# Transformer block: gated linear attention, differential attention, feed-forward network

A Trainium2 kernel in Tile, and a series of changes to it. Each change is traced through the code, then its result is given.

The kernel runs in stages that pass intermediate tensors through DRAM tiles. It first does the modulated normalisation and the q, k and v projections, then chunked gated linear attention, then differential softmax attention per head and block of 512 queries, and finally the output projection and the feed-forward network. Most large products use operands split into a high and a low F32R part and sum three TensorE matmuls in one PSUM group; ScalarE makes the high part and VectorE the low part. In the third stage `softmax` for one block is interleaved with `av_part` for the previous block, which transposes the probabilities and accumulates over 18 key tiles into `po`. Tile pools rotate the SBUF and PSUM slots, and the framework derives all semaphores from the recorded reads and writes, those of DRAM tiles included.

## The inputs

The reference program's inputs, by name, type and shape:

~~~text
x: float32 [1, 2048, 1024]
c: float32 [1, 1024]
ctx: float32 [1, 256, 1024]
c_ctx: float32 [1024]
w_mod: float32 [1, 1024, 6144]
b_mod: float32 [1, 6144]
norm1_g: float32 [1, 1024]
w_in: float32 [1, 1024, 3104]
gla_gate_up: float32 [1, 2, 16, 256]
gla_gate_bias: float32 [1, 2, 256]
gla_norm_g: float32 [1, 128]
diff_q_norm_g: float32 [1, 64]
diff_k_norm_g: float32 [1, 64]
diff_lambda_q: float32 [1, 2, 64]
diff_lambda_k: float32 [1, 2, 64]
diff_norm_g: float32 [1, 128]
w_out: float32 [1, 1024, 1024]
norm2_g: float32 [1, 1024]
w_ffn_in: float32 [1, 1024, 5632]
w_ffn_out: float32 [1, 2816, 1024]
~~~

## The kernel

This version passes the check below. Parts that the changes do not touch are left out, as marked.

~~~python
import math
from contextlib import ExitStack
import numpy as np
import concourse.bass as bass
import concourse.tile as tile
from concourse import mybir
from concourse.masks import make_identity
from concourse._compat import with_exitstack
F32 = mybir.dt.float32
F32R = mybir.dt.float32r
AF = mybir.ActivationFunctionType
ALU = mybir.AluOpType
AX = mybir.AxisListType
PSUM = bass.MemoryType.PSUM
DRAM = bass.MemoryType.DRAM
P = 128
D = 1024
KT = 8
SEQ = 2048
CTX = 256
NK = SEQ + CTX
NG = NK // 256
NT = SEQ // P
HID = 2816
NH = HID // P
EPS = 1e-6
LAM_INIT = 0.8 - 0.6 * math.exp(-0.3 * 0)
GCOLS = 1568
LEVELS = (1, 2, 4, 8, 16, 32, 64)
@with_exitstack
def dit_block(ctx: ExitStack, tc: tile.TileContext, x, c, cx, c_ctx, w_mod, b_mod, norm1_g, w_in, gate_up,
# ... lines 32 to 34 left out
    V, S, T, G = nc.vector, nc.scalar, nc.tensor, nc.gpsimd
    load = nc.sync.dma_start
    store = nc.sync.dma_start
    def loadr(o, i):
        nc.gpsimd.dma_start(o, i)
    def storer(o, i):
        nc.gpsimd.dma_start(o, i)
    const = ctx.enter_context(tc.tile_pool(name="const", bufs=1))
    dram = ctx.enter_context(tc.tile_pool(name="dram", bufs=1, space=DRAM))
    def dtile(name, shape, dt=F32):
        return dram.tile(list(shape), dt, name=name, tag=name)
    def ctile(name, shape, dt=F32):
        return const.tile(list(shape), dt, name=name, tag=name)
    def f(ap):
        return ap.bitcast(F32)
    def mul(o, a, b, eng=None):
        (eng or V).tensor_tensor(out=o, in0=a, in1=b, op=ALU.mult)
    def add(o, a, b, eng=None):
        (eng or V).tensor_tensor(out=o, in0=a, in1=b, op=ALU.add)
    def sub(o, a, b, eng=None):
        (eng or V).tensor_tensor(out=o, in0=a, in1=b, op=ALU.subtract)
    def split(hi, lo, src):
        S.activation(hi, src, AF.Copy)
        sub(lo, src, f(hi))
    def mm3(ps, a, b, start, stop):
        T.matmul(ps, a[0], b[0], start=start, stop=False)
        T.matmul(ps, a[0], b[1], start=False, stop=False)
        T.matmul(ps, a[1], b[0], start=False, stop=stop)
    ident = ctile("ident", [P, P])
    make_identity(nc, ident)
    ones = ctile("ones", [P, P])
    G.memset(ones, 1.0)
# ... lines 67 to 75 left out
    Tall = ctile("Tall", [P, NT + 2, 4])
    sb_d = dtile("sb", [64, 512])
    dgain = ctile("dgain", [P, 1])
    gbias = cols[:, 49:53]
# ... lines 80 to 86 left out
    glagain = ctile("glagain", [P, P])
    gt_d = [dtile("gt1", [P, D]), dtile("gt2", [P, D])]
    hd = [(dtile(f"hdh{g}", [P, KT, 256], F32R), dtile(f"hdl{g}", [P, KT, 256], F32R)) for g in range(NG)]
    rs_d = [dtile(f"rs{t}", [P, 512]) for t in range(NT)]
    qi_d = [dtile(f"qi{t}", [P, 512]) for t in range(NT)]
    oi_d = [dtile(f"oi{t}", [P, 512]) for t in range(NT)]
    su_d = [(dtile(f"sf{t}", [64, 512]), dtile(f"ub{t}", [64, 512])) for t in range(NT)]
    qh_d, ql_d = dtile("qh", [P, 4, SEQ], F32R), dtile("ql", [P, 4, SEQ], F32R)
    kh_d, kl_d = dtile("kh", [P, 4, NK], F32R), dtile("kl", [P, 4, NK], F32R)
    vh_d, vl_d = dtile("vh", [P, NK // P, 512], F32R), dtile("vl", [P, NK // P, 512], F32R)
    md_d = [[dtile(f"md{h}_{t}", [P, P]) for t in range(NT)] for h in range(4)]
    x1_d = [dtile(f"x1_{t}", [P, D]) for t in range(NT)]
    h2_d = [(dtile(f"h2h{g}", [P, KT, 512], F32R), dtile(f"h2l{g}", [P, KT, 512], F32R)) for g in range(2)]
    def rms_rstd(pool, ss, n, width, nm):
        sd = pool.tile([P, width], F32, name=nm + "_sd", tag=nm + "_sd")
        S.activation(sd, ss, AF.Sqrt, bias=eps_t, scale=1.0 / n)
        rs = pool.tile([P, width], F32, name=nm + "_rs", tag=nm + "_rs")
        V.reciprocal(rs, sd)
        return rs
    def modulated(xin, pool, psp, Ac, Bc, hh, hl, nm):
        xn = []
        for t in range(2):
            n_t = pool.tile([P, D], F32, name="xn", tag="xn")
            ss = pool.tile([P, 1], F32, name="ss", tag="ss")
# ... lines 111 to 114 left out
        for kp in range(KT // 2):
            ps = psp.tile([P, 2, 256], F32, name="tp", tag="tp")
            ht = pool.tile([P, 2, 256], F32, name="ht", tag="ht")
            for j in range(2):
                k = 2 * kp + j
                for t in range(2):
                    T.transpose(ps[:, j, t * P:(t + 1) * P], xn[t][:, k * P:(k + 1) * P], ident)
            for j in range(2):
                k = 2 * kp + j
# ... lines 124 to 126 left out
    with ExitStack() as st:
        wsh = st.enter_context(tc.tile_pool(name="s12w", bufs=1))
        hsh = st.enter_context(tc.tile_pool(name="s12h", bufs=2))
        st1 = st.enter_context(ExitStack())
        wp = st1.enter_context(tc.tile_pool(name="s1w", bufs=1))
        wk = st1.enter_context(tc.tile_pool(name="s1k", bufs=2))
        raw = st1.enter_context(tc.tile_pool(name="s1r", bufs=2))
        ps_mm = st1.enter_context(tc.tile_pool(name="s1mm", bufs=4, space=PSUM))
        ps_tp = st1.enter_context(tc.tile_pool(name="s1tp", bufs=2, space=PSUM))
        ps_t4 = st1.enter_context(tc.tile_pool(name="s1t4", bufs=2, space=PSUM))
        rows = wp.tile([69, P], F32, name="rows")
# ... lines 138 to 147 left out
        psr = ps_tp.tile([P, 2, 256], F32, name="tp", tag="tp")
        T.transpose(psr[:, 0, 0:69], rows, ident[0:69, 0:69])
        V.tensor_copy(cols, psr[:, 0, 0:69])
        V.tensor_scalar(out=dgain, in0=cols[:, 48:49], scalar1=1.0 - LAM_INIT, scalar2=None, op0=ALU.mult)
        pmod = [ps_mm.tile([P, 512], F32, name="mm", tag="mm") for _ in range(4)]
        for k in range(KT):
            wm = raw.tile([P, 2 * D], F32, name="wr", tag="wr")
# ... lines 155 to 157 left out
        psc = ps_tp.tile([P, 2, 256], F32, name="tp", tag="tp")
        pscv = psc[:, 0, 0:32].rearrange("p (u k s) -> p u s k", u=2, s=2)
        for j in range(4):
            modr = wk.tile([2, 512], F32, name="w", tag="w")
            V.tensor_copy(modr, pmod[j][0:2, :])
            for i in range(4):
                T.transpose(psc[:, 0, 8 * j + 2 * i:8 * j + 2 * i + 2], modr[:, i * P:(i + 1) * P], ident[0:2, 0:2])
        for s in range(2):
            add(B1[:, s, :], pscv[:, 0, s, :], b1col[:, 0, :])
# ... lines 167 to 172 left out
        lq = wp.tile([P, P], F32, name="lq")
        lk = wp.tile([P, P], F32, name="lk")
# ... lines 175 to 177 left out
        le = wp.tile([P, 2], F32, name="le")
# ... lines 179 to 181 left out
        gq = wp.tile([P, 64], F32, name="gq")
        gk = wp.tile([P, 64], F32, name="gk")
# ... lines 184 to 186 left out
        def load_w(tag, o0, n):
            wh = wsh.tile([P, KT, n], F32R, name=f"wh{tag}", tag=f"wh{tag}")
            wl = wsh.tile([P, KT, n], F32R, name=f"wl{tag}", tag=f"wl{tag}")
            for a in range(0, n, 256):
                m = min(256, n - a)
                w = raw.tile([P, KT, 256], F32, name="wr", tag="wr")
                load(w[:, :, 0:m], w_in[0, :, o0 + a:o0 + a + m].rearrange("(k p) n -> p k n", p=P))
                split(wh[:, :, a:a + m], wl[:, :, a:a + m], w[:, :, 0:m])
            return wh, wl
# ... lines 196 to 199 left out
        def mod_tail(step):
            i, k0 = divmod(step * 4, KT)
            if k0 == 0:
                tail_acc[i] = wk.tile([P, D], F32, name="macc", tag="macc", bufs=1)
            acc = tail_acc[i]
            for k in range(k0, k0 + 4):
                wm = raw.tile([P, D], F32, name="wm", tag="wm")
                load(wm, w_mod[0, k * P:(k + 1) * P, (2 + i) * D:(3 + i) * D])
                if k == 0:
                    V.tensor_scalar(out=acc, in0=wm, scalar1=cols[:, k:k + 1], scalar2=None, op0=ALU.mult)
                else:
                    V.scalar_tensor_tensor(out=acc, in0=wm, scalar=cols[:, k:k + 1], in1=acc, op0=ALU.mult, op1=ALU.add)
            if k0 == 0:
                return
            if i in (0, 3):
                dst = wk.tile([P, D], F32, name="xt", tag="xt")
                load(dst, b_mod[0:1, (2 + i) * D:(3 + i) * D].broadcast_to([P, D]))
                for j in range(2):
                    ps = ps_mm.tile([P, 512], F32, name="mm", tag="mm")
                    T.matmul(ps, ones, acc[:, j * 512:(j + 1) * 512], start=True, stop=True)
                    add(dst[:, j * 512:(j + 1) * 512], ps, dst[:, j * 512:(j + 1) * 512])
                store(gt_d[0 if i == 0 else 1], dst)
            else:
                ps = ps_mm.tile([P, 512], F32, name="mm", tag="mm")
                for k in range(KT):
                    T.matmul(ps[:, k:k + 1], acc[:, k * P:(k + 1) * P], ones[:, 0:1], start=True, stop=True)
                if i == 1:
                    add(B2, ps[:, 0:KT], b2col[:, 0:KT])
                else:
                    add(A2, ps[:, 0:KT], b2col[:, KT:2 * KT])
                    V.scalar_tensor_tensor(out=A2, in0=A2, scalar=1.0, in1=n2g, op0=ALU.add, op1=ALU.mult)
        def build(g):
            s = 1 if g == 0 else 0
            xin = []
            for t in range(2):
                xt = wk.tile([P, D], F32, name="xt", tag="xt")
                load(xt, cx[0, t * P:(t + 1) * P, :] if g == 0 else x[0, ((g - 1) * 2 + t) * P:((g - 1) * 2 + t + 1) * P, :])
                xin.append(xt)
            hh = hsh.tile([P, KT, 256], F32R, name="hh", tag="hh")
            hl = hsh.tile([P, KT, 256], F32R, name="hl", tag="hl")
            modulated(xin, wk, ps_tp, A1[:, s, :], B1[:, s, :], hh, hl, f"m{g}")
            storer(hd[g][0], hh)
            storer(hd[g][1], hl)
            return hh, hl
        def proj_group(g, hh, hl, which):
            for t in range(2):
                tt = 2 * g + t
                lt = tt - 2
                hs = slice(t * P, (t + 1) * P)
                if g > 0:
                    rc = wk.tile([P, 2, 64], F32, name="rc", tag="rc")
                    load(rc[:, 0, :], cosf[lt * P:(lt + 1) * P, :])
                    load(rc[:, 1, :], sinf[lt * P:(lt + 1) * P, :])
                for i in which:
                    ps = ps_mm.tile([P, 512], F32, name="mm", tag="mm")
                    for k in range(KT):
                        mm3(ps, (hh[:, k, hs], hl[:, k, hs]), (wd[i][0][:, k, :], wd[i][1][:, k, :]), k == 0, k == KT - 1)
                    if i == 2:
                        vh = wk.tile([P, 512], F32R, name="th", tag="th")
                        vl = wk.tile([P, 512], F32R, name="tl", tag="tl")
                        split(vh, vl, ps)
                        storer(vh_d[:, tt, :], vh)
                        storer(vl_d[:, tt, :], vl)
                        continue
                    u = wk.tile([P, 8, 64], F32, name="u", tag="u")
                    w = wk.tile([P, 8, 64], F32, name="w", tag="w")
                    uf, wf = (a.rearrange("p e d -> p (e d)") for a in (u, w))
                    S.activation(uf, ps, AF.Square)
                    ss = wk.tile([P, 8], F32, name="ss", tag="ss")
# ... lines 269 to 275 left out
                    else:
                        gc = wk.tile([P, 2, 64], F32, name="gc", tag="gc")
# ... lines 278 to 284 left out
                        r2 = wk.tile([P, 8, 64], F32, name="r2", tag="r2", bufs=1)
# ... lines 286 to 292 left out
                    pt = ps_t4.tile([P, 4, P], F32, name="t4", tag="t4")
                    for h in range(4):
                        T.transpose(pt[:, h, :], wf[:, h * P:(h + 1) * P], ident)
                    th = wk.tile([P, 4, P], F32R, name="th", tag="th")
                    tl = wk.tile([P, 4, P], F32R, name="tl", tag="tl")
                    split(th, tl, pt)
                    if i == 0:
                        storer(qh_d[:, :, lt * P:(lt + 1) * P], th)
                        storer(ql_d[:, :, lt * P:(lt + 1) * P], tl)
                    else:
                        storer(kh_d[:, :, tt * P:(tt + 1) * P], th)
                        storer(kl_d[:, :, tt * P:(tt + 1) * P], tl)
        order = list(reversed(range(NG)))
        tiles = {NG - 1: build(NG - 1)}
# ... lines 307 to 324 left out
        wk = st.enter_context(tc.tile_pool(name="s2k", bufs=2))
        gl = st.enter_context(tc.tile_pool(name="s2g", bufs=2))
        gz = st.enter_context(tc.tile_pool(name="s2z", bufs=1))
        ps_mm = st.enter_context(tc.tile_pool(name="s2mm", bufs=3, space=PSUM))
        ps_z = st.enter_context(tc.tile_pool(name="s2zz", bufs=1, space=PSUM))
        ps_lv = st.enter_context(tc.tile_pool(name="s2lv", bufs=2, space=PSUM))
        ps_gm = st.enter_context(tc.tile_pool(name="s2gm", bufs=2, space=PSUM))
        U8 = mybir.dt.uint8
        msk = gz.tile([P, 7, P], U8, name="msk")
        mskf = wk.tile([P, 7 * P], F32, name="eq", tag="eq")
# ... lines 335 to 337 left out
        for b in LEVELS:
            z = gz.tile([P, 4, P], F32, name=f"kz{b}")
# ... lines 340 to 342 left out
        WG = [(0, 512), (512, 512), (1024, 272), (1296, 272)]
        wg = [wg0, wg1] + [tuple(w[:, :, a:a + 272] for w in wg23) for a in (0, 272)]
        def gproj_group(g):
            eqs, evs, als = [], [], []
            if g < 2:
                hh, hl = tiles[g]
            else:
                hh = hsh.tile([P, KT, 256], F32R, name="hh", tag="hh")
                hl = hsh.tile([P, KT, 256], F32R, name="hl", tag="hl")
                loadr(hh, hd[g][0])
                loadr(hl, hd[g][1])
            for t in range(2):
                tt = g * 2 + t
                lt = tt - 2
                hs = slice(t * P, (t + 1) * P)
                for i, (o0, n) in enumerate(WG):
                    a0 = 256 if (g == 0 and i == 0) else 0
                    if g == 0 and i == 2:
                        continue
                    ps = ps_mm.tile([P, 512], F32, name="mm", tag="mm")
                    for k in range(KT):
                        mm3(ps[:, 0:n - a0], (hh[:, k, hs], hl[:, k, hs]),
                            (wg[i][0][:, k, a0:n], wg[i][1][:, k, a0:n]), k == 0, k == KT - 1)
                    if i == 0:
                        e0 = a0 // 64
                        ev = wk.tile([P, 8, 2, 64], F32, name="eq", tag="eq", bufs=2)
                        eqs.append(ev)
                        S.activation(ev[:, e0:8], ps[:, 0:n - a0].rearrange("p (e d) -> p e d", d=64).unsqueeze(2)
                                     .broadcast_to([P, 8 - e0, 2, 64]), AF.Copy)
                        continue
                    if i == 1:
                        ev = wk.tile([P, 512], F32, name="ev", tag="ev", bufs=4)
                        evs.append(ev)
                        S.activation(ev, ps, AF.Copy)
                        continue
                    rn = 272 if i == 2 else 240
                    if g > 0:
                        rt = wk.tile([P, 272], F32, name="rt", tag="rt")
                        S.activation(rt[:, 0:rn], ps[:, 0:rn], AF.Silu)
                        store(rs_d[lt][:, 0:272] if i == 2 else rs_d[lt][:, 272:512], rt[:, 0:rn])
                    if i == 3:
                        dn = wk.tile([P, 32], F32, name="dn", tag="dn")
                        V.tensor_copy(dn, ps[:, 240:272])
                        dT = wk.tile([32, P], F32, name="dT", tag="dT")
                        pt = ps_z.tile([P, 4, P], F32, name="z", tag="z")
                        T.transpose(pt[0:32, 0, :], dn, ident)
                        V.tensor_copy(dT, pt[0:32, 0, :])
                        al = wk.tile([P, 4, P], F32, name="al", tag="al", bufs=4)
                        zm = wk.tile([P, 4, P], F32, name="zm", tag="zm", bufs=1)
                        pz = ps_z.tile([P, 4, P], F32, name="z", tag="z")
                        for h in range(4):
                            T.matmul(pz[:, h, :], gw[:, h].rearrange("r z d -> r (z d)"), dT, start=True, stop=True)
                            S.activation(al[:, h, :], pz[:, h, :], AF.Abs, bias=gbias[:, h:h + 1])
                            V.tensor_scalar(out=zm[:, h, :], in0=pz[:, h, :], scalar1=gbias[:, h:h + 1], scalar2=0.0,
                                            op0=ALU.add, op1=ALU.min)
                        S.activation(al, al, AF.Exp, scale=-1.0)
                        S.activation(al, al, AF.Ln, bias=one_t)
                        sub(zm, zm, al)
                        S.activation(al, zm, AF.Exp, scale=1.0 / 16.0)
                        als.append(al)
            for t in range(2):
                tok[2 * g + t] = (eqs[t], evs[t], als[t])
        state = {}
        def gla_chunk(tt):
# ... lines 407 to 409 left out
            if lat:
                pq = ps_gm.tile([P, 4, P], F32, name="gm", tag="gm")
                for h in range(4):
                    T.transpose(pq[:, h, :], qk[:, h].rearrange("p r d -> p (r d)"), ident)
                qq = gl.tile([P, 4, P], F32, name="qq", tag="qq")
                V.scalar_tensor_tensor(out=qq, in0=pq, scalar=0.125, in1=Tl, op0=ALU.mult, op1=ALU.mult)
                sd = gl.tile([P, 4, 64], F32, name="sd", tag="sd", bufs=1)
                V.scalar_tensor_tensor(out=sd, in0=qk[:, 0:4, 0, :], scalar=0.25, in1=qk[:, 4:8, 0, :], op0=ALU.mult, op1=ALU.mult)
                s4 = gl.tile([P, 4], F32, name="s4", tag="s4")
                V.tensor_reduce(out=s4, in_=sd, axis=AX.X, op=ALU.add)
                at = gl.tile([P, 4, P], F32, name="at", tag="at")
                G.memset(at, 0.0)
            pk = ps_gm.tile([P, 4, P], F32, name="gm", tag="gm")
            for h in range(4):
                T.transpose(pk[:, h, :], qk[:, 4 + h].rearrange("p r d -> p (r d)"), ident)
            kk = gl.tile([P, 4, P], F32, name="kk", tag="kk")
            S.activation(kk, pk, AF.Copy)
            lo, hi = slice(0, 64), slice(64, 128)
            def halves(t, b, rows_, s_):
                return t[rows_].rearrange("p h (n s b) -> p (h n) s b", s=2, b=b)[:, :, s_, :]
            for li, b in enumerate(LEVELS):
                n = 4 * P // (2 * b)
                Tv = Tl.rearrange("p h (n s) -> p (h n) s", s=2)
                def tb(rows_, s_):
                    return Tv[rows_, :, s_:s_ + 1].broadcast_to([64, n, b])
                if lat:
                    z = kz[li]
                    S.activation(halves(z, b, lo, 0), halves(kk, b, lo, 0), AF.Copy)
                    S.activation(halves(z, b, hi, 1), halves(kk, b, hi, 1), AF.Copy)
                    pl = ps_lv.tile([P, 4, P], F32, name="lv", tag="lv")
                    for h in range(4):
                        T.matmul(pl[:, h, :], z[:, h, :], qq[:, h, :], start=True, stop=True)
                    mb = msk[:, li:li + 1, :].broadcast_to([P, 4, P])
                    V.copy_predicated(at, mb, pl)
                    mul(halves(qq, b, lo, 1), halves(qq, b, lo, 1), tb(lo, 0))
                    mul(halves(qq, b, hi, 0), halves(qq, b, hi, 0), tb(hi, 1))
                mul(halves(kk, b, lo, 0), halves(kk, b, lo, 0), tb(lo, 1))
                mul(halves(kk, b, hi, 1), halves(kk, b, hi, 1), tb(hi, 0))
                if b < 64:
                    Tn = gl.tile([P, 4, P // (2 * b)], F32, name=f"T{2 * b}", tag=f"T{2 * b}", bufs=1)
                    mul(Tn.rearrange("p h n -> p (h n)"), Tv[:, :, 0], Tv[:, :, 1])
                    Tl = Tn
                else:
                    mul(Tall[:, tt, :], Tv[:, :, 0], Tv[:, :, 1])
            pn = ps_gm.tile([P, 4, P], F32, name="gm", tag="gm")
            for h in range(4):
                T.transpose(pn[:, h, :], kk[:, h, :], ident)
            kn = gl.tile([P, 4, P], F32, name="kn", tag="kn", bufs=1)
            S.activation(kn, pn, AF.Copy)
            pu = ps_gm.tile([P, 4, P], F32, name="gm", tag="gm")
            for h in range(4):
                T.matmul(pu[:, h, :], kn[:, h, :], vv[:, h * P:(h + 1) * P], start=True, stop=True)
            if tt == 0:
                S0 = gl.tile([P, 4, P], F32, name="S", tag="S")
                V.tensor_copy(S0, pu)
                state["S"] = S0
            elif tt == 1:
                S1 = gl.tile([P, 4, P], F32, name="S", tag="S")
# ... lines 468 to 471 left out
                Ub = gl.tile([P, 4, P], F32, name="Ub", tag="Ub", bufs=1)
                Sb = gl.tile([P, 4, P], F32, name="oi", tag="oi", bufs=1)
                V.tensor_copy(Ub[hi], pu[hi])
                for h in range(4):
                    V.scalar_tensor_tensor(out=Sb[hi, h, :], in0=Ub[hi, h, :], scalar=Tall[hi, 0, h:h + 1],
                                           in1=S0[hi, h, :], op0=ALU.mult, op1=ALU.add)
                store(sb_d, Sb[hi].rearrange("p h d -> p (h d)"))
                state["S"] = S1
            else:
                S0 = state["S"]
                S1 = gl.tile([P, 4, P], F32, name="S", tag="S")
                store(su_d[lt][0], S0[lo].rearrange("p h d -> p (h d)"))
                for h in range(4):
                    V.scalar_tensor_tensor(out=S1[lo, h, :], in0=S0[lo, h, :], scalar=Tall[lo, tt, h:h + 1],
                                           in1=pu[lo, h, :], op0=ALU.mult, op1=ALU.add)
                Ub = gl.tile([P, 4, P], F32, name="Ub", tag="Ub", bufs=1)
                S.activation(Ub[hi], pu[hi], AF.Copy)
                store(su_d[lt][1], Ub[hi].rearrange("p h d -> p (h d)"))
                state["S"] = S1
                store(qi_d[lt], qq.rearrange("p h t -> p (h t)"))
                po = ps_gm.tile([P, 4, P], F32, name="gm", tag="gm")
                for h in range(4):
                    T.matmul(po[:, h, :], at[:, h, :], vv[:, h * P:(h + 1) * P], start=True, stop=True)
                oi = gl.tile([P, 4, P], F32, name="oi", tag="oi", bufs=1)
                for h in range(4):
                    V.scalar_tensor_tensor(out=oi[:, h, :], in0=vv[:, h * P:(h + 1) * P], scalar=s4[:, h:h + 1],
                                           in1=po[:, h, :], op0=ALU.mult, op1=ALU.add)
                store(oi_d[lt], oi.rearrange("p h d -> p (h d)"))
        gproj_group(0)
        for g in range(NG):
            if g + 1 < NG:
                gproj_group(g + 1)
            for t in range(2):
                gla_chunk(2 * g + t)
    with ExitStack() as st:
        kv = st.enter_context(tc.tile_pool(name="s3kv", bufs=1))
        qp = st.enter_context(tc.tile_pool(name="s3q", bufs=2))
        sp = st.enter_context(tc.tile_pool(name="s3s", bufs=2))
        ap = st.enter_context(tc.tile_pool(name="s3a", bufs=3))
        sm = st.enter_context(tc.tile_pool(name="s3m", bufs=4))
        ps_s = st.enter_context(tc.tile_pool(name="s3ps", bufs=4, space=PSUM))
        ps_t = st.enter_context(tc.tile_pool(name="s3pt", bufs=2, space=PSUM))
        ps_o = st.enter_context(tc.tile_pool(name="s3po", bufs=1, space=PSUM))
        ps_n = st.enter_context(tc.tile_pool(name="s3pn", bufs=1, space=PSUM))
        NKT = NK // P
        CH = [(0, 512), (512, 512), (1024, 512), (1536, 512), (2048, 256)]
        negi = kv.tile([P, P], F32R, name="negi")
        S.activation(negi, ident, AF.Copy, scale=-1.0)
        heads = {}
        def load_head(h):
            k1 = [kv.tile([P, NK], F32R, name=f"k1{c_}", tag=f"k1{c_}", bufs=2) for c_ in range(2)]
            vh = kv.tile([P, NKT, P], F32R, name="vh", tag="vh")
            vl = kv.tile([P, NKT, P], F32R, name="vl", tag="vl")
            for c_ in range(2):
                cs = slice(c_ * 64, (c_ + 1) * 64)
                ns = slice((1 - c_) * 64, (2 - c_) * 64)
                loadr(k1[c_][cs, :], kh_d[cs, h, :])
                loadr(k1[c_][ns, :], kl_d[cs, h, :])
            loadr(vh, vh_d[:, :, h * P:(h + 1) * P])
            loadr(vl, vl_d[:, :, h * P:(h + 1) * P])
            heads[h] = (k1, vh, vl)
        def load_q(h, qb):
            qd = [qp.tile([P, 512], F32R, name=f"qd{c_}", tag=f"qd{c_}") for c_ in range(2)]
            ql = qp.tile([P, 512], F32R, name="ql", tag="ql")
            qs = slice(qb * 512, (qb + 1) * 512)
            for c_ in range(2):
                for r in range(2):
                    loadr(qd[c_][r * 64:(r + 1) * 64, :], qh_d[c_ * 64:(c_ + 1) * 64, h, qs])
            loadr(ql, ql_d[:, h, qs])
            return qd, ql
        def softmax(h, qb, i, q):
            k1 = heads[h][0]
            qd, ql = q
            qs = slice(i * P, (i + 1) * P)
            pr = [sp.tile([P, NK], F32, name="p0", tag="p0", bufs=8), sp.tile([P, NK], F32, name="p1", tag="p1", bufs=2)]
            ls = []
            for c_ in range(2):
                mx = sm.tile([P, 5], F32, name="mx", tag="mx")
                cs = slice(c_ * 64, (c_ + 1) * 64)
                for j, (o0, n) in enumerate(CH):
                    ps = ps_s.tile([P, 512], F32, name="s", tag="s")
                    T.matmul(ps[:, 0:n], qd[c_][:, qs], k1[c_][:, o0:o0 + n], start=True, stop=False)
                    T.matmul(ps[:, 0:n], ql[cs, qs], k1[c_][cs, o0:o0 + n], start=False, stop=True)
                    V.tensor_scalar(out=pr[c_][:, o0:o0 + n], in0=ps[:, 0:n], scalar1=1.0, scalar2=-3.0e38,
                                    op0=ALU.mult, op1=ALU.max, accum_out=mx[:, j:j + 1])
                nm = sm.tile([P, 1], F32, name="nm", tag="nm")
                V.tensor_reduce(out=nm, in_=mx, axis=AX.X, op=ALU.max, negate=True)
                l = l0all[:, qb * 4 + i, h:h + 1] if c_ == 0 else sm.tile([P, 1], F32, name="l1", tag="l1")
                S.activation(pr[c_], pr[c_], AF.Exp, bias=nm, accum_out=l)
                ls.append(l)
            r1 = sm.tile([P, 1], F32, name="r1", tag="r1")
            V.reciprocal(r1, ls[1])
            cf = sm.tile([P, 1], F32, name="cf", tag="cf")
# ... lines 565 to 567 left out
        def av_part(h, qb, a, kts, po):
            vh, vl = heads[h][1:3]
            for kt in kts:
                pt = ps_t.tile([P, 4, P], F32, name="t", tag="t")
                for i in range(4):
                    T.transpose(pt[:, i, :], a[i][:, kt * P:(kt + 1) * P], ident)
                ah = ap.tile([P, 512], F32R, name="ah", tag="ah")
                al = ap.tile([P, 512], F32R, name="al", tag="al")
                ptf = pt.rearrange("p i q -> p (i q)")
                if True:
                    split(ah, al, ptf)
                else:
                    S.activation(ah, ptf, AF.Copy)
                    T.matmul(ptf, negi, ah, start=False, stop=True, skip_group_check=True)
                    S.activation(al, ptf, AF.Copy)
                T.matmul(po, vh[:, kt, :], ah, start=kt == 0, stop=False)
                T.matmul(po, vl[:, kt, :], ah, start=False, stop=False)
                T.matmul(po, vh[:, kt, :], al, start=False, stop=kt == NKT - 1)
        def av_end(h, qb, po):
            ot = ap.tile([P, 512], F32, name="ot", tag="ot", bufs=1)
            S.activation(ot, po, AF.Copy)
            pn = ps_n.tile([P, 4, P], F32, name="n", tag="n")
            for i in range(4):
                T.transpose(pn[:, i, :], ot[:, i * P:(i + 1) * P], ident)
            on = ap.tile([P, 4, P], F32, name="on", tag="on", bufs=1)
            S.activation(on, pn, AF.Copy)
            for i in range(4):
                store(md_d[h][qb * 4 + i], on[:, i, :])
        prev = None
        blocks = [(h, qb) for h in range(4) for qb in range(4)]
        cuts = [0, 5, 9, 14, 18]
        for blk in blocks + [None]:
# ... lines 600 to 605 left out
            if prev is not None:
                po = ps_o.tile([P, 512], F32, name="o", tag="o")
            for i in range(4):
                if blk is not None:
                    a.append(softmax(h, qb, i, q))
                if prev is not None:
                    av_part(prev[0], prev[1], prev[2], range(cuts[i], cuts[i + 1]), po)
            if prev is not None:
                av_end(prev[0], prev[1], po)
            prev = (h, qb, a) if blk is not None else None
    with ExitStack() as st:
        h2p = st.enter_context(tc.tile_pool(name="s45h", bufs=1))
        st1 = st.enter_context(ExitStack())
        wp = st1.enter_context(tc.tile_pool(name="s4w", bufs=1))
        wk = st1.enter_context(tc.tile_pool(name="s4k", bufs=2))
        ps_mm = st1.enter_context(tc.tile_pool(name="s4mm", bufs=3, space=PSUM))
        ps_tp = st1.enter_context(tc.tile_pool(name="s4tp", bufs=3, space=PSUM))
        gt1 = wk.tile([P, D], F32, name="xn", tag="xn")
        load(gt1, gt_d[0])
        gl = st1.enter_context(tc.tile_pool(name="s4g", bufs=2))
        ps_gm = st1.enter_context(tc.tile_pool(name="s4gm", bufs=2, space=PSUM))
        state = {}
        wh = wp.tile([P, KT, D], F32R, name="woh")
        wl = wp.tile([P, KT, D], F32R, name="wol")
        for k in range(KT):
            w = wk.tile([P, D], F32, name="mx", tag="mx")
# ... lines 632 to 634 left out
        def gla_out(lt, mixt):
            lo, hi = slice(0, 64), slice(64, 128)
            St = gl.tile([P, 4, P], F32, name="S", tag="S")
# ... lines 638 to 640 left out
            else:
                Ub = gl.tile([P, 4, P], F32, name="Ub", tag="Ub", bufs=1)
# ... lines 643 to 647 left out
            qi = gl.tile([P, 4, P], F32, name="qq", tag="qq", bufs=1)
            load(qi.rearrange("p h t -> p (h t)"), qi_d[lt])
            oi = gl.tile([P, 4, P], F32, name="kk", tag="kk", bufs=1)
            load(oi.rearrange("p h d -> p (h d)"), oi_d[lt])
            rt = gl.tile([P, 512], F32, name="vv", tag="vv", bufs=1)
            load(rt, rs_d[lt])
            po = ps_gm.tile([P, 4, P], F32, name="gm", tag="gm")
# ... lines 655 to 657 left out
            sq = gl.tile([P, 4, P], F32, name="at", tag="at", bufs=1)
            S.activation(sq, oi, AF.Square)
            ss = gl.tile([P, 4], F32, name="gss", tag="gss")
# ... lines 661 to 666 left out
        def prep(lt):
            mx = wk.tile([P, D], F32, name="mx", tag="mx")
# ... lines 669 to 671 left out
            xt = wk.tile([P, D], F32, name="xt", tag="xt")
            load(xt, x[0, lt * P:(lt + 1) * P, :])
            sq = wk.tile([P, P], F32, name="sq", tag="sq")
            ss = wk.tile([P, 4], F32, name="ss4", tag="ss4")
            l2 = wk.tile([P, 4], F32, name="l2", tag="l2")
# ... lines 677 to 681 left out
            sd = wk.tile([P, 4], F32, name="sd4", tag="sd4")
            S.activation(sd, ss, AF.Sqrt, scale=1.0 / P)
            rs = wk.tile([P, 4], F32, name="rs4", tag="rs4")
# ... lines 685 to 688 left out
            mh = wk.tile([P, KT, P], F32R, name="mh", tag="mh")
            ml = wk.tile([P, KT, P], F32R, name="ml", tag="ml")
            for u in range(2):
                pt = ps_tp.tile([P, 4, P], F32, name="tp", tag="tp")
# ... lines 693 to 702 left out
        def main(lt, mh, ml, xt):
            x1 = wk.tile([P, D], F32, name="x1", tag="x1", bufs=3)
            for j in range(2):
                ps = ps_mm.tile([P, 512], F32, name="mm", tag="mm")
                js = slice(j * 512, (j + 1) * 512)
                for k in range(KT):
                    mm3(ps, (mh[:, k, :], ml[:, k, :]), (wh[:, k, js], wl[:, k, js]), k == 0, k == KT - 1)
                add(x1[:, js], ps, xt[:, js])
            store(x1_d[lt], x1)
            return x1
        def mod2(g, x1s):
            b, o0 = (g % 4) // 2, (g % 2) * 256
            if g % 2:
                h2[b] = [h2p.tile([P, KT, 512], F32R, name=f"h2_{b}_{u}", tag=f"h2_{b}_{u}") for u in range(2)]
            hh, hl = (t_[:, :, o0:o0 + 256] for t_ in h2[b])
            modulated(x1s, wk, ps_tp, A2, B2, hh, hl, f"f{g}")
            if g >= 4 and g % 2 == 0:
                for u in range(2):
                    storer(h2_d[b][u], h2[b][u])
# ... lines 722 to 736 left out
        hp_ = st.enter_context(tc.tile_pool(name="s5h", bufs=1))
        raw = st.enter_context(tc.tile_pool(name="s5r", bufs=2))
        wp = st.enter_context(tc.tile_pool(name="s5w", bufs=2))
        wk = st.enter_context(tc.tile_pool(name="s5k", bufs=2))
        ps_g = st.enter_context(tc.tile_pool(name="s5g", bufs=2, space=PSUM))
        ps_o = st.enter_context(tc.tile_pool(name="s5o", bufs=4, space=PSUM))
        gt2 = hp_.tile([P, D], F32, name="gt2")
        load(gt2, gt_d[1])
        for half in (0, 1):
            acc = []
            if half == 1:
                h2 = [[h2p.tile([P, KT, 512], F32R, name=f"h2_{b}_{u}", tag=f"h2_{b}_{u}") for u in range(2)]
# ... lines 749 to 752 left out
            for t in range(8):
                a = hp_.tile([P, D], F32, name=f"acc{t}", tag=f"acc{t}")
# ... lines 755 to 757 left out
            for j in range(NH):
                w = raw.tile([P, KT, 2, P], F32, name="wi", tag="wi")
                for u in range(2):
                    load(w[:, :, u, :], w_fi[0, :, u * HID + j * P:u * HID + (j + 1) * P].rearrange("(k p) n -> p k n", p=P))
                wih = wp.tile([P, KT, 2, P], F32R, name="wih", tag="wih")
                wil = wp.tile([P, KT, 2, P], F32R, name="wil", tag="wil")
                split(wih, wil, w)
                wo = raw.tile([P, D], F32, name="wo", tag="wo", bufs=1)
                load(wo, w_fo[0, j * P:(j + 1) * P, :])
                mul(wo, wo, gt2)
                woh = wp.tile([P, D], F32R, name="woh", tag="woh", bufs=3)
                wol = wp.tile([P, D], F32R, name="wol", tag="wol", bufs=3)
                split(woh, wol, wo)
                act = []
                for b in range(2):
                    pg = ps_g.tile([P, 512], F32, name="g", tag="g")
                    pu = ps_g.tile([P, 512], F32, name="u", tag="u")
# ... lines 775 to 778 left out
                    gt = wk.tile([P, 512], F32, name="gt", tag="gt")
                    S.activation(gt, pg, AF.Silu)
                    mul(gt, pu, gt)
                    ah = wk.tile([P, 512], F32R, name="ah", tag="ah", bufs=5)
                    al = wk.tile([P, 512], F32R, name="al", tag="al", bufs=5)
# ... lines 784 to 786 left out
                if len(pend) == 2:
                    for t in range(8):
                        b, ts_ = t // 4, slice((t % 4) * P, (t % 4 + 1) * P)
                        for jj in range(2):
                            js = slice(jj * 512, (jj + 1) * 512)
                            ps = ps_o.tile([P, 512], F32, name="o", tag="o")
# ... lines 793 to 799 left out
_INS = ["x", "c", "ctx", "c_ctx", "w_mod", "b_mod", "norm1_g", "w_in", "gla_gate_up", "gla_gate_bias", "gla_norm_g",
        "diff_q_norm_g", "diff_k_norm_g", "diff_lambda_q", "diff_lambda_k", "diff_norm_g", "w_out", "norm2_g",
        "w_ffn_in", "w_ffn_out"]
def _constants():
    t = np.arange(SEQ)
    row = (t // 64).astype(np.float32)
    col = (t % 64).astype(np.float32)
    inv = np.float32(10000.0) ** (-np.arange(16, dtype=np.float32) / np.float32(16))
    ang = np.stack([row[:, None] * inv, col[:, None] * inv], axis=1).astype(np.float32)
    cos, sin = np.cos(ang), np.sin(ang)
    cosf = np.stack([cos, cos], axis=2).reshape(SEQ, 64).astype(np.float32)
    sinf = np.stack([-sin, sin], axis=2).reshape(SEQ, 64).astype(np.float32)
    i = np.arange(P)
    lmask = np.stack([((i[:, None] // b) ^ 1) == (i[None, :] // b) for b in LEVELS], axis=1).astype(np.float32)
    return {"cosf": cosf, "sinf": sinf, "lmask": np.ascontiguousarray(lmask)}
def kernel(**inputs):
# ... lines 816 to 819 left out
    for name in _INS:
        a = np.ascontiguousarray(inputs[name])
        arrays[f"in_{name}"] = a
        args.append(nc.dram_tensor(f"in_{name}", a.shape, mybir.dt.from_np(a.dtype), kind="ExternalInput").ap())
    for name, a in _constants().items():
        arrays[f"const_{name}"] = a
        args.append(nc.dram_tensor(f"const_{name}", a.shape, mybir.dt.from_np(a.dtype), kind="ExternalInput").ap())
    res = nc.dram_tensor("res", (1, SEQ, D), F32, kind="ExternalOutput").ap()
# ... lines 828 to 832 left out
~~~

## The check

Each version is built for the chip and then run in the instruction-level simulator with its race detector on. The run must end, and the outputs must be finite and agree with the reference within bounds. A version can fail by a data race (a PSUM bank conflict among them), a semaphore race, a deadlock, NaN or inf, wrong values, a read of memory that it has not written, or a refusal by the build. The simulator fills memory that was never written with NaN and refuses most reads of bytes that still belong to an earlier tile. Tile gives a tile its slot at its first write; tiles of one tag take their slots in the order in which the code first writes them, while other ready work may be reordered; a deadlock over slots is found when the kernel is built.

## Change 1, to the kernel above

~~~diff
--- before.py
+++ after.py
@@ -93,7 +93,8 @@
     su_d = [(dtile(f"sf{t}", [64, 512]), dtile(f"ub{t}", [64, 512])) for t in range(NT)]
     qh_d, ql_d = dtile("qh", [P, 4, SEQ], F32R), dtile("ql", [P, 4, SEQ], F32R)
     kh_d, kl_d = dtile("kh", [P, 4, NK], F32R), dtile("kl", [P, 4, NK], F32R)
-    vh_d, vl_d = dtile("vh", [P, NK // P, 512], F32R), dtile("vl", [P, NK // P, 512], F32R)
+    vh_d, vl_d = dtile("vh", [P, NK // P // 3, 512], F32R), dtile("vl", [P, NK // P // 3, 512], F32R)
+    vf_d = dtile("vf", [P, NK // P // 3, 2, 512])
     md_d = [[dtile(f"md{h}_{t}", [P, P]) for t in range(NT)] for h in range(4)]
     x1_d = [dtile(f"x1_{t}", [P, D]) for t in range(NT)]
     h2_d = [(dtile(f"h2h{g}", [P, KT, 512], F32R), dtile(f"h2l{g}", [P, KT, 512], F32R)) for g in range(2)]
@@ -255,11 +256,16 @@
                     for k in range(KT):
                         mm3(ps, (hh[:, k, hs], hl[:, k, hs]), (wd[i][0][:, k, :], wd[i][1][:, k, :]), k == 0, k == KT - 1)
                     if i == 2:
+                        if tt % 3:
+                            vf = wk.tile([P, 512], F32, name="u", tag="u")
+                            S.activation(vf, ps, AF.Copy)
+                            store(vf_d[:, tt // 3, tt % 3 - 1, :], vf)
+                            continue
                         vh = wk.tile([P, 512], F32R, name="th", tag="th")
                         vl = wk.tile([P, 512], F32R, name="tl", tag="tl")
                         split(vh, vl, ps)
-                        storer(vh_d[:, tt, :], vh)
-                        storer(vl_d[:, tt, :], vl)
+                        storer(vh_d[:, tt // 3, :], vh)
+                        storer(vl_d[:, tt // 3, :], vl)
                         continue
                     u = wk.tile([P, 8, 64], F32, name="u", tag="u")
                     w = wk.tile([P, 8, 64], F32, name="w", tag="w")
@@ -520,8 +526,9 @@
         heads = {}
         def load_head(h):
             k1 = [kv.tile([P, NK], F32R, name=f"k1{c_}", tag=f"k1{c_}", bufs=2) for c_ in range(2)]
-            vh = kv.tile([P, NKT, P], F32R, name="vh", tag="vh")
-            vl = kv.tile([P, NKT, P], F32R, name="vl", tag="vl")
+            vh = kv.tile([P, NKT // 3, P], F32R, name="vh", tag="vh")
+            vl = kv.tile([P, NKT // 3, P], F32R, name="vl", tag="vl")
+            vf = kv.tile([P, NKT // 3, 2, P], F32, name="vf", tag="vf")
             for c_ in range(2):
                 cs = slice(c_ * 64, (c_ + 1) * 64)
                 ns = slice((1 - c_) * 64, (2 - c_) * 64)
@@ -529,7 +536,8 @@
                 loadr(k1[c_][ns, :], kl_d[cs, h, :])
             loadr(vh, vh_d[:, :, h * P:(h + 1) * P])
             loadr(vl, vl_d[:, :, h * P:(h + 1) * P])
-            heads[h] = (k1, vh, vl)
+            load(vf, vf_d[:, :, :, h * P:(h + 1) * P])
+            heads[h] = (k1, vh, vl, vf)
         def load_q(h, qb):
             qd = [qp.tile([P, 512], F32R, name=f"qd{c_}", tag=f"qd{c_}") for c_ in range(2)]
             ql = qp.tile([P, 512], F32R, name="ql", tag="ql")
@@ -566,23 +574,23 @@
             V.scalar_tensor_tensor(out=pr[0], in0=pr[1], scalar=cf, in1=pr[0], op0=ALU.mult, op1=ALU.add)
             return pr[0]
         def av_part(h, qb, a, kts, po):
-            vh, vl = heads[h][1:3]
+            vh, vl, vf = heads[h][1:4]
             for kt in kts:
                 pt = ps_t.tile([P, 4, P], F32, name="t", tag="t")
                 for i in range(4):
                     T.transpose(pt[:, i, :], a[i][:, kt * P:(kt + 1) * P], ident)
-                ah = ap.tile([P, 512], F32R, name="ah", tag="ah")
-                al = ap.tile([P, 512], F32R, name="al", tag="al")
                 ptf = pt.rearrange("p i q -> p (i q)")
-                if True:
+                if kt % 3 == 0:
+                    ah = ap.tile([P, 512], F32R, name="ah", tag="ah")
+                    al = ap.tile([P, 512], F32R, name="al", tag="al")
                     split(ah, al, ptf)
+                    T.matmul(po, vh[:, kt // 3, :], ah, start=kt == 0, stop=False)
+                    T.matmul(po, vl[:, kt // 3, :], ah, start=False, stop=False)
+                    T.matmul(po, vh[:, kt // 3, :], al, start=False, stop=False)
                 else:
-                    S.activation(ah, ptf, AF.Copy)
-                    T.matmul(ptf, negi, ah, start=False, stop=True, skip_group_check=True)
-                    S.activation(al, ptf, AF.Copy)
-                T.matmul(po, vh[:, kt, :], ah, start=kt == 0, stop=False)
-                T.matmul(po, vl[:, kt, :], ah, start=False, stop=False)
-                T.matmul(po, vh[:, kt, :], al, start=False, stop=kt == NKT - 1)
+                    at = ap.tile([P, 512], F32, name="at", tag="at")
+                    S.activation(at, ptf, AF.Copy)
+                    T.matmul(po, vf[:, kt // 3, kt % 3 - 1, :], at, start=False, stop=kt == NKT - 1)
         def av_end(h, qb, po):
             ot = ap.tile([P, 512], F32, name="ot", tag="ot", bufs=1)
             S.activation(ot, po, AF.Copy)
~~~

The change stores two of every three value tiles as single fp32 tiles in `vf_d` and multiplies them in `av_part` by an fp32 `at`, keeping the split form for the rest. Two things are to be checked: whether every slot of `vh_d`, `vl_d` and `vf_d` that `load_head` reads was written with the `tt` that `av_part` expects, and whether `po` stays one accumulation group over all `kt`.

`tt = 2 * g + t` spans 0 to 17 over nine groups. The kernel above passes the check while its `load_head` reads all 18 slots of `vh_d`, so the `i == 2` branch is reached for every `tt`. The six `tt` with `tt % 3 == 0` now go to `vh_d` and `vl_d` at `tt // 3`, 0 to 5. The other twelve go to `vf_d` at `tt // 3, tt % 3 - 1`, one for each of its 6 x 2 slots. `av_part` applies the same formulas to `kt`, so every slot is written and holds the expected tile.

`cuts` hands `av_part` the `kt` 0 to 17 in order. `kt` 0 takes the split branch and alone has `start=True`; `kt` 17 leaves remainder 2, so the fp32 matmul carries `stop=True`. The four PSUM pools hold 4 + 2 + 1 + 1 banks, so the transposes into `pt` clear no bits in the bank of `po`. All 29 later matmuls add to the first.

In SBUF the value tiles shrink by 6144 bytes per partition, exactly what three `at` slots take.

Verdict: it passes the check.

Result: the version passed the check.

## Change 2, to the kernel above

~~~diff
--- before.py
+++ after.py
@@ -574,7 +574,7 @@
                 ah = ap.tile([P, 512], F32R, name="ah", tag="ah")
                 al = ap.tile([P, 512], F32R, name="al", tag="al")
                 ptf = pt.rearrange("p i q -> p (i q)")
-                if True:
+                if kt % 2:
                     split(ah, al, ptf)
                 else:
                     S.activation(ah, ptf, AF.Copy)
~~~

For even `kt`, the change forms `al` by accumulating `negi` times `ah` onto `ptf` in PSUM and copying the result, while odd `kt` keeps `split`. Two things are to be checked: whether the four transposes leave the written-bits of `pt` set over all the columns onto which the `negi` matmul must add, and whether that matmul writes `ptf` only after the copy into `ah` has read it.

`pt` is `[P, 4, P]` in F32, 2048 bytes per partition, one whole bank. Four transposes fill it, 128 columns each. `ps_t` rotates two banks whose bits earlier tiles have set, yet each transpose must overwrite, so each acts as the first matmul of its own group. The Trainium skill's page "PSUM — Partial Sum Buffer" says that such a matmul clears the written-bits of its whole bank, not the data, and sets them only on its own columns. After `i` = 3, the bits are set on columns 384 to 511 and clear on 0 to 383.

The copy into `ah` reads `ptf` before `T.matmul(ptf, negi, ah, start=False, ...)`, which needs `ah`, so that order holds. The matmul adds on the last 128 columns and overwrites the other 384 with `-ah`.

There `al` becomes `-ah` instead of the small remainder. The three products sum to `vh`·`ah` + `vl`·`ah` - `vh`·`ah`, leaving only `vl`·`ah`. Query tiles `i` = 0 to 2 lose nearly all of nine of their 18 key tiles.

Verdict: it gives wrong values.

Result: the version gave wrong values.

~~~text
output 0 (1, 2048, 1024): relative error 1.450e-01 (under 2e-2 is asked for); farthest at (0, 265, 256): -137.00177001953125 for -89.80513763427734
~~~

## Change 3, on top of change 1

~~~diff
--- before.py
+++ after.py
@@ -256,11 +256,6 @@
                     for k in range(KT):
                         mm3(ps, (hh[:, k, hs], hl[:, k, hs]), (wd[i][0][:, k, :], wd[i][1][:, k, :]), k == 0, k == KT - 1)
                     if i == 2:
-                        if tt % 3:
-                            vf = wk.tile([P, 512], F32, name="u", tag="u")
-                            S.activation(vf, ps, AF.Copy)
-                            store(vf_d[:, tt // 3, tt % 3 - 1, :], vf)
-                            continue
                         vh = wk.tile([P, 512], F32R, name="th", tag="th")
                         vl = wk.tile([P, 512], F32R, name="tl", tag="tl")
                         split(vh, vl, ps)
@@ -521,8 +516,6 @@
         ps_n = st.enter_context(tc.tile_pool(name="s3pn", bufs=1, space=PSUM))
         NKT = NK // P
         CH = [(0, 512), (512, 512), (1024, 512), (1536, 512), (2048, 256)]
-        negi = kv.tile([P, P], F32R, name="negi")
-        S.activation(negi, ident, AF.Copy, scale=-1.0)
         heads = {}
         def load_head(h):
             k1 = [kv.tile([P, NK], F32R, name=f"k1{c_}", tag=f"k1{c_}", bufs=2) for c_ in range(2)]
~~~

The change removes the branch of `proj_group` that stores fp32 value tiles to `vf_d`, so every `tt` takes the split path, and removes `negi`. Two things are to be checked: whether every byte of `vf_d` that `load_head` loads into `vf` has been written, and whether slot `tt // 3` of `vh_d` and `vl_d` finally holds the tile that `av_part` uses when `kt % 3 == 0`.

`vf_d` entered with the diff that made the version it starts from, and that diff writes it in one line, `store(vf_d[:, tt // 3, tt % 3 - 1, :], vf)`. The present change deletes that line. `load(vf, vf_d[:, :, :, h * P:(h + 1) * P])` in `load_head` stays and reads all 6 x 2 slots. No store precedes it, so the load has no store to wait for, and every element that it brings into `vf` comes from unwritten memory.

Every `tt` now reaches `storer(vh_d[:, tt // 3, :], vh)`, so each of the six slots receives three tiles. Tiles 0 and 1 belong to group 0, where `t` 0 precedes `t` 1, so tile 1 overwrites tile 0 in slot 0. `av_part` at `kt` 0 expects tile 0 there. This is a second fault, which would give finite but wrong products.

The load of `vf` is met first: `load_head` fills the head's tiles before `av_part` uses any of them. NaN is in `vf_d` at the first head's load, and twelve of the 18 `kt` need what it loads. Removing `negi` matters to neither place, since `av_part` here does not read it.

Verdict: it produces NaN or inf.

Result: the version produced NaN or inf.

~~~text
NonfiniteError: vf_189 has 196608 nan elements, 100%
~~~
